# A change to a kernel

A Trainium2 kernel in raw Bass. Each change is traced through the code before it is run; then its result is given, and at the end why.

## The inputs

From the reference program:

~~~python
D_MODEL = 2048
BATCH = 1
SEQ = 512
DEPTH = 1
HEAD_DIM = 64
N_HEADS_A = 16
N_HEADS_B = 16
N_KV_B = 2
REP_B = N_HEADS_B // N_KV_B
D_A = N_HEADS_A * HEAD_DIM
D_B = N_HEADS_B * HEAD_DIM
D_KV_B = N_KV_B * HEAD_DIM
D_MIX = D_A + D_B
IN_COLS = 3 * D_A + D_B + 2 * D_KV_B
N_ALIBI = N_HEADS_A + N_HEADS_B
DILATED_CFG = ((128, 1), (512, 4), (2048, 16))
SWA_WINDOW = 128
BLK = 128
D_FF = -(-(8 * D_MODEL) // (3 * 256)) * 256
EPS = 1e-6
kernel_name = "hybrid_dilated_swa_sink_alibi"
_drawn_inputs = setup_inputs
def setup_inputs(seed: int = 0) -> dict:
    key = jax.random.key(seed)
    ks = jax.random.split(key, 12)
    f32 = jnp.float32
    x = jax.random.normal(ks[0], (BATCH, SEQ, D_MODEL), f32)
    attn_norm = 1.0 + 0.05 * jax.random.normal(ks[1], (DEPTH, D_MODEL), f32)
    w_in = jax.random.normal(ks[2], (DEPTH, D_MODEL, IN_COLS), f32) * D_MODEL ** -0.5
    sinks = 0.5 * jax.random.normal(ks[3], (DEPTH, N_HEADS_B), f32)
    out_norm_a = 1.0 + 0.05 * jax.random.normal(ks[4], (DEPTH, D_A), f32)
    out_norm_b = 1.0 + 0.05 * jax.random.normal(ks[5], (DEPTH, D_B), f32)
    w_out = jax.random.normal(ks[6], (DEPTH, D_MIX, D_MODEL), f32) * D_MIX ** -0.5
    ffn_norm = 1.0 + 0.05 * jax.random.normal(ks[7], (DEPTH, D_MODEL), f32)
    w_gate = jax.random.normal(ks[8], (DEPTH, D_MODEL, D_FF), f32) * D_MODEL ** -0.5
    w_up = jax.random.normal(ks[9], (DEPTH, D_MODEL, D_FF), f32) * D_MODEL ** -0.5
    w_down = jax.random.normal(ks[10], (DEPTH, D_FF, D_MODEL), f32) * D_FF ** -0.5
    final_norm = 1.0 + 0.05 * jax.random.normal(ks[11], (D_MODEL,), f32)
    return {"x": x, "attn_norm": attn_norm, "w_in": w_in, "sinks": sinks,
            "out_norm_a": out_norm_a, "out_norm_b": out_norm_b, "w_out": w_out,
            "ffn_norm": ffn_norm, "w_gate": w_gate, "w_up": w_up, "w_down": w_down,
            "final_norm": final_norm}
def setup_inputs(seed=0):
    import zlib
    import numpy as np
    out = dict(_drawn_inputs(seed))
    spreads = {}
    factors = {}
    for name, (base, spread) in spreads.items():
        noise = np.random.default_rng([zlib.crc32(name.encode()), seed]).standard_normal(out[name].shape)
        drawn = base * np.exp(spread * noise) if base else spread * noise
        out[name] = __import__('jax').numpy.asarray(drawn.astype(out[name].dtype))
    for name, factor in factors.items():
        out[name] = (out[name] * factor).astype(out[name].dtype)
    return out
~~~

## The kernel

This version passes the check below. Parts that the changes do not touch are left out, as marked.

~~~python
import numpy as np
import concourse.bass as bass
from concourse import mybir
from concourse.alu_op_type import AluOpType as ALU
ACT = mybir.ActivationFunctionType
AX_X = mybir.AxisListType.X
F32 = mybir.dt.float32
F32R = mybir.dt.float32r
BYTES = 4
P = 128
SEQ = 512
D = 2048
DH = 64
HEADS = 16
D_A = HEADS * DH
D_KV = 2 * DH
IN_COLS = 3 * D_A + D_A + 2 * D_KV
FF = 5632
EPS = 1e-6
NT = SEQ // P
KD = D // P
NC = D // SEQ
PAIRS = HEADS // 2
RING = 4
AHEAD = RING - 1
UNIT = 512
WINDOW = 128
BIG = 1.0e30
FLOOR = 3.0e38
U_KVB = 0
U_PAIR = 8
U_OUT = U_PAIR + 16 * PAIRS
U_DOWN = U_OUT + 64
TILES = FF // P
CHUNK = 8
CHUNKS = (TILES - 4) // CHUNK
U_LAST = U_DOWN + 4 * CHUNK * CHUNKS
G_MIX = 8
G_DOWN = G_MIX + NC
TAKEN_MIX = 4 * G_DOWN
TAKEN_DOWN = TAKEN_MIX + 16 * CHUNKS
DOUBLES = KD // 4
QUAD = 7
HALF = SEQ // 2
RING_T = 3
ALL_T = DOUBLES * TILES
FIRST = [(0, 0), (0, 1), (0, 2), (1, 0), (1, 1), (1, 2), (0, 3), (1, 3)]
MIX_PLACE = (1, 3, 2, 0)
LOOP_G = 6
BANK_Q, BANK_K, BANK_V = 0, 1, 4
BANK_S = (2, 3)
BANK_PT, BANK_O = 5, 7
BANK_G = (0, 4, 6, 1)
BANK_X = (2, 3, 5, 7)
BANK_SET = (BANK_G, BANK_X)
X_PARTS = ((0, 1), (1, 2), (2, 3), (3, 4), (4, 5), (5, 6), (6, 8), (8, 10), (10, 12), (12, 14), (14, 16))
X_ORDER = ("x0", "w0", "x1", "x2", "x3", "w1", "x4", "x5", "w2", "x6", "w3", "x7", "x8", "w4", "x9", "w5", "x10", "w6", "w7")
HEAD_START = (("h", 0), ("w", 0), ("h", 1), ("h", 2), ("h", 3), ("w", 1), ("h", 4), ("h", 5), ("w", 2), ("h", 6), ("h", 7),
              ("w", 3), ("h", 8), ("h", 9), ("w", 4), ("h", 10), ("h", 11), ("l", 0), ("w", 5), ("h", 12), ("h", 13), ("w", 6), ("h", 14),
              ("h", 15), ("l", 1), ("w", 7), ("w", 8), ("l", 2), ("r", 0), ("w", 9), ("l", 3), ("r", 1), ("w", 10), ("r", 2))
CB_KB, CB_VB = 32, 33
BANK_KB, BANK_VB = 2, 3
WARM = 12
FIRST_SQ = NT
LAST = [(t, n) for n in range(NC) for t in (0, 1)] + [(t, n) for t in (2, 3) for n in range(NC)]
LAST_BANK = (0, 4, 6, 1, 2, 3, 5, 7)
PRODUCTS = [(1, 6, 0, 0), (4, 0, 0, 1), (0, 4, 1, 0), (6, 3, 1, 1), (2, 5, 2, 0), (3, 1, 2, 1), (5, 2, 3, 0)]
BOTH, CROSS, OTHER, SPREAD = 0, 1, 2, 3
SEVEN = [(0, 4, 4), (6, 3, 5), (5, 2, 6), (2, 5, 1), (3, 1, 2), (1, 6, 0), (4, 0, 3)]
SEVEN_BANK = (0, 4, 6, 1, 2, 3, 5)
WIDE_ORDER = ((("both", 0, QUAD), ("low", 0, QUAD)), (("low", 0, QUAD), ("both", 0, QUAD)),
              (("both", 0, QUAD), ("low", 0, QUAD)), (("low", 0, 4), ("both", 0, QUAD), ("low", 4, QUAD)))
POSTS = 5
BANK_R2 = 7
SPREAD_T = 25
S_A = [(3, 2, 0, 0, 512, 768), (2, 3, 0, 0, 384, 384), (0, 3, 384, 0, 128, 0), (1, 2, 0, 0, 256, 128)]
S_B = [(0, 2, 0, 0, 128, 0), (1, 2, 128, 0, 256, 128), (2, 3, 0, 128, 256, 384), (3, 3, 256, 256, 256, 640)]
E_A = {b: (e, k0) for b, _, _, k0, _, e in S_A}
E_B = {b: (e, k0) for b, _, _, k0, _, e in S_B}
PT_A = [[(0, (0, 1, 2, 3), 0)], [(1, (1, 2, 3), 0), (3, (3,), 384)], [(2, (2, 3), 0)]]
PT_B = [[(0, (0, 1), 0), (1, (1, 2), 256)], [(2, (2, 3), 0), (3, (3,), 256)]]
ROUNDS = 10
HEAD = [("A", 0, 0), ("A", 1, 3), ("B", 0, 6), ("B", 1, 8)]
def build(nc, x, x_turned, gain_cols, w_in, sinks, w_out, w_gu, w_down, final_norm, c_dist, c_lnm, c_band, c_slope, c_ident, x_mid, gu_mid, out):
    spot = [(nc.sbuf_base + 63) // 64 * 64]
    def sb(name, shape, dt=F32, at=None):
        place = spot[0] if at is None else at
        size = int(np.prod(shape[1:])) * BYTES
        t = nc.alloc_sbuf_tensor_at(name, shape, dt, offset=place)
        if at is None:
            spot[0] = place + (size + 31) // 32 * 32
        assert place + size <= nc.sbuf_usable_end, name
        ends[name] = place + size
        return t
    ends = {}
    ident = sb("ident", [P, P])
    ones = sb("ones", [P, P])
    gains = sb("gains", [P, 2 * KD + 2 * PAIRS])
    sink = sb("sink", [P, HEADS])
    neg_sink = sb("neg_sink", [P, HEADS])
    slope = sb("slope", [P, 2 * HEADS])
    half = sb("half", [P, 8])
    tick = sb("tick", [P, 20])
    sums = sb("sums", [P, NT, NC])
    total = sb("total", [P, NT])
    mean = sb("mean", [P, 8])
    inv = sb("inv", [P, 8])
    neg_gain = sb("neg_gain", [P, KD])
    r2_sign = sb("r2_sign", [P, NT])
    place_w = spot[0]
    spot[0] += 1024
    raw = sb("raw", [P, RING, UNIT])
    w_hi = sb("w_hi", [P, RING, UNIT], F32R)
    w_lo = sb("w_lo", [P, RING, UNIT], F32R)
    place_x = spot[0]
    h_hi = sb("h_hi", [P, KD, SEQ], F32R)
    place_y = spot[0]
    h_lo = sb("h_lo", [P, KD, SEQ], F32R)
    place_o = spot[0]
    o_t = sb("o_t", [P, 2 * PAIRS, SEQ])
    place_g = spot[0]
    act_hi = sb("act_hi", [P, 4, SEQ], F32R)
    act_lo = sb("act_lo", [P, 4, SEQ], F32R)
    kb_all = sb("kb_all", [P, SEQ], at=place_g)
    vb_all = sb("vb_all", [P, NT, P], at=place_g + 2048)
    x_first = sb("x_first", [P, KD, SEQ], at=place_o)
    place_att = spot[0]
# ... lines 128 to 149 left out
    T_SIZE, RAW_SIZE, S_SIZE = 14336, 9216, 7168
# ... lines 151 to 174 left out
    junk_last = sb("junk_last", [P, SEQ], at=place_x)
# ... lines 176 to 180 left out
    down_hi = sb("down_hi", [P, CHUNK, SEQ], F32R, at=place_s)
    down_lo = sb("down_lo", [P, CHUNK, SEQ], F32R, at=place_s + 16384)
    x_res = sb("x_res", [P, NT, D], at=place_s + 32768)
    g_fin = sb("g_fin", [P, D], at=place_att)
    o_fin = sb("o_fin", [P, NC, SEQ], at=place_att + 8192)
    last_hi = sb("last_hi", [P, 12, SEQ], F32R, at=place_att + 16384)
    last_lo = sb("last_lo", [P, 12, SEQ], F32R, at=place_att + 40960)
    bank = [nc.alloc_psum_tensor(f"bank{i}", [P, 512], F32) for i in range(8)]
    def sem(name):
        return nc.alloc_semaphore(name)
# ... lines 191 to 197 left out
    sq_done, total_done, mean_done, inv_done = sem("sq_done"), sem("total_done"), sem("mean_done"), sem("inv_done")
# ... lines 199 to 213 left out
    grp_ready, grp_taken, y_done = sem("grp_ready"), sem("grp_taken"), sem("y_done")
# ... lines 215 to 226 left out
    scaled, stored = sem("scaled"), sem("stored")
    last_ready, gained, scaled_act = sem("last_ready"), sem("gained"), sem("scaled_act")
    w_out2 = w_out[0]
    w_down2 = w_down[0]
    x2, out2 = x[0], out[0]
    G_ATTN, G_FFN, G_OUT = 0, KD, 2 * KD
    block = nc.Block()
    block.__enter__()
    def col_in(kind, p):
        return {"q": 0, "k": PAIRS, "v": 2 * PAIRS, "qb": 3 * PAIRS}[kind] + p
    def ahead(v4, s):
        return (v4, AHEAD) if s == 0 else (v4 + 1, s - 1)
    def x_part(k):
        return next(i for i, (k0, k1) in enumerate(X_PARTS) if k0 <= k < k1)
    def mix_bank(n, q):
        return bank[BANK_SET[n % 2][q]]
    def last_weights(n, k):
        if n == 0:
            return w_hi[:, k, :], w_lo[:, k, :]
        return last_hi[:, 4 * n + k - 4, :], last_lo[:, 4 * n + k - 4, :]
    def mix_act(k):
        return (act_hi[:, k, :], act_lo[:, k, :]) if k < 4 else (act2_hi[:, k - 4, :], act2_lo[:, k - 4, :])
    def with_bank(blocks, i):
        return max(j for j, b in enumerate(blocks) if b[1] == blocks[i][1]) + 1
    def wait_group(eng, group, t, last_unit):
        if t < NT - 1:
            eng.wait_ge(grp_ready, 3 * group + t + 1)
        else:
            eng.wait_ge(w_used, last_unit + 1)
    def place_of(i, j):
        return FIRST[j] if isinstance(i, int) and i == 0 and j < 8 else (LOOP_G * i + j // DOUBLES, j % DOUBLES)
    def used_by(i, gj):
        return (7, 8)[gj] if isinstance(i, int) and i == 0 and gj < 2 else 4 * (LOOP_G * i + gj) + 4
    def taken_by(i, gj):
        g = LOOP_G * i + gj
        return 4 * (g + 1) if isinstance(g, int) and g < 2 else 14 * g - 6
    def half_banks(gj, which):
        return bank[BANK_SET[gj % 2][which]][:, :].rearrange("p (a c) -> p a c", c=HALF)
    def double_loads(r, g, d):
        four = t_raw[r][:, :, :, :].rearrange("p a q c -> p (a q c)")
        for i, at in ((0, 0), (1, 7 * HALF)):
            yield (four[:, at:at + SEQ], w_gu[bass.ds(g, 1), d, i, :, :].rearrange("o p c -> (o p) c"))
    @block.sync
    def _(sp):
        def load(u4, s, src, first=False):
            if not first:
                sp.wait_ge(w_lo_done, 4 * u4 - 3 + s)
            sp.dma_start(raw[:, s, :], src).then_inc(raw_loaded[s], 16)
        def tall(cb, j):
            return w_in[bass.ds(cb, 1), j, :, :].rearrange("o p c -> (o p) c")
# ... lines 277 to 295 left out
        def load_double(i, j):
            r = j % RING_T
            g, d = place_of(i, j)
            loads = list(double_loads(r, g, d))
            sp.wait_ge(t_lo_done, 24 * i + j - 2)
            for dst, src in loads:
                sp.dma_start(dst, src).then_inc(t_loaded[r], 16)
        sp.wait_ge(w_lo_done, U_DOWN)
        for dst, src in double_loads(2, 0, 2):
            sp.dma_start(dst, src).then_inc(t_loaded[2], 16)
        for j in range(3, 8):
            load_double(0, j)
# ... lines 308 to 310 left out
        def load_gu(i, k):
            src = gu_mid[bass.ds(8 * i + k, 1), :, :].rearrange("o p c -> p (o c)")
            if isinstance(i, int) and i < 2:
                sp.wait_ge(gu_stored, 16 * (8 * i + k + 1))
            if not (isinstance(i, int) and i == 0):
                sp.wait_ge(act_lo_done, 16 + 8 * (i - 1) + k + 1)
            sp.dma_start(gu_s[k][:, :, :].rearrange("p a c -> p (a c)"), src).then_inc(gu_loaded[k], 16)
        def load_down(i, s):
            n, k = s // 8, s % 8
            load(U_DOWN // 4 + 8 * i + s // 4, s % 4, w_down2[bass.ds(i * 1024 + P * k, P), 512 * n:512 * (n + 1)])
        sp.wait_ge(rbc_ready, 2)
        load_gu(0, 0)
        sp.wait_ge(t_lo_done, ALL_T - 2)
        for s in range(4):
            load_down(0, s)
        for k in (1, 2):
            sp.wait_ge(t_lo_done, ALL_T - 1)
            load_gu(0, k)
        for k in (3, 4):
            sp.wait_ge(t_lo_done, ALL_T)
            load_gu(0, k)
        for s in range(4, 32):
            load_down(0, s)
            if 4 <= s < 7:
                sp.wait_ge(t_used, ALL_T)
                load_gu(0, s + 1)
            if s in (8, 11, 18, 25):
                n = (8, 11, 18, 25).index(s)
                sp.wait_ge(x_spilled[n], 16)
                sp.dma_start(x_res[:, :, 512 * n:512 * (n + 1)],
                             x_mid[:, 512 * n:512 * (n + 1)].rearrange("(t p) c -> p t c", p=P)).then_inc(x_back[n], 16)
            if 16 <= s < 24:
                load_gu(1, s - 16)
        sp.wait_ge(gu_stored, 16 * TILES)
        with sp.Fori(1, CHUNKS - 1) as i:
            for s in range(32):
                load_down(i, s)
                if 8 <= s < 16:
                    load_gu(i + 1, s - 8)
        for s in range(32):
            load_down(CHUNKS - 1, s)
            if 8 <= s < 12:
                load_gu(CHUNKS, s - 8)
        for n in range(NC):
            for k in range(4):
                load(U_LAST // 4 + n, k, w_down2[FF - 512 + P * k:FF - 512 + P * (k + 1), 512 * n:512 * (n + 1)])
        for t in range(NT - 1):
            sp.wait_ge(scaled, t + 1)
            sp.dma_start(out2[P * t:P * (t + 1), :], x_res[:, t, :]).then_inc(stored, 16)
        sp.wait_ge(scaled, NT)
        sp.dma_start(out2[P * (NT - 1):SEQ, 0:D // 2], x_res[:, NT - 1, 0:D // 2]).then_inc(stored, 16)
        sp.wait_ge(stored, 16 * (NT + 1))
    @block.tensor
    def _(pe):
        def three(out_ap, st_hi, st_lo, mv_hi, mv_lo, start, stop):
            nc.tensor.matmul(out_ap, st_hi, mv_hi, start=start, stop=False, skip_group_check=True)
            nc.tensor.matmul(out_ap, st_lo, mv_hi, start=False, stop=False, skip_group_check=True)
            return nc.tensor.matmul(out_ap, st_hi, mv_lo, start=False, stop=stop, skip_group_check=True)
        def turn_mix(n):
            pe.wait_ge(grp_taken, 4 * (G_MIX + n) + 4)
            for q in range(NT):
                b = mix_bank(n, q)
                for t in range(NT):
                    mm = nc.tensor.transpose(b[:, P * t:P * (t + 1)], x_mix[n][:, t, P * q:P * (q + 1)], ident[:, :])
                mm.then_inc(xt_ready, 1)
        def spread_r(wide, count, b):
            pe.wait_ge(wide_done, count)
            for t in range(NT):
                mm = nc.tensor.matmul(bank[b][:, P * t:P * (t + 1)], wide[:, t, :], ident[:, :], start=True, stop=True)
            mm.then_inc(rbc_ready, 1)
        def tall_unit(u4, j, b, hh, hl):
            pe.wait_ge(w_lo_done, 4 * u4 + j + 1)
            for k in range(4):
                ws = slice(P * k, P * (k + 1))
                mm = three(bank[b][:, :], w_hi[:, j, ws], w_lo[:, j, ws], hh[:, 4 * j + k, :], hl[:, 4 * j + k, :],
                           j == 0 and k == 0, j == 3 and k == 3)
            mm.then_inc(w_used, 1)
        def first_unit(m):
            j = m // 2
            pe.wait_ge(w_lo_done, m + 1)
            for k in range(4):
                ws = slice(P * k, P * (k + 1))
                if m % 2 == 0:
                    pe.wait_ge(xt_lo_done, 4 * j + k + 1)
                mm = three(bank[(BANK_KB, BANK_VB)[m % 2]][:, :], w_hi[:, m % 4, ws], w_lo[:, m % 4, ws],
                           h_hi[:, 4 * j + k, :], h_lo[:, 4 * j + k, :], j == 0 and k == 0, j == 3 and k == 3)
            mm.then_inc(w_used, 1)
        def wide_products(t, b, ah, al, k, slot, first, last):
            ts = slice(P * t, P * (t + 1))
            nc.tensor.matmul(b[:, :], ah[:, ts], w_hi[:, slot, :], start=first, stop=False, skip_group_check=True)
            nc.tensor.matmul(b[:, :], ah[:, ts], w_lo[:, slot, :], start=False, stop=False, skip_group_check=True)
            return nc.tensor.matmul(b[:, :], al[:, ts], w_hi[:, slot, :], start=False, stop=last, skip_group_check=True)
        def out_unit(g, s):
# ... lines 404 to 407 left out
            for t in range(NT):
                if k == 0 and g + n > 0:
                    pe.wait_ge(grp_taken, 16 * g + 4 * n + t - 3)
                elif k == 0:
                    pe.wait_ge(acc_taken, 2 + 4 * PAIRS if BANK_G[t] == BANK_K else 1 + 4 * PAIRS)
# ... lines 413 to 416 left out
        def mix_unit(n, k):
# ... lines 418 to 421 left out
            for t in range(NT):
                if k == 0 and n == 0:
                    pe.wait_ge(grp_taken, 4 * (G_MIX - 1) + t + 1)
                elif k == 0 and n > 1:
                    pe.wait_ge(s_raw_done, 10 * (n - 1))
# ... lines 427 to 467 left out
        def down_unit(i, s):
            n, k = s // 8, s % 8
            group = G_DOWN + 4 * i + n
            pe.wait_ge(w_lo_done, U_DOWN + 32 * i + s + 1)
            if n == 0:
                pe.wait_ge(act_lo_done, 16 + 8 * i + k + 1)
            for t in range(NT):
                if k == 0 and isinstance(i, int) and i == 0 and n == 0:
                    pe.wait_ge(bank_taken, taken_by(0, TILES - 2) + 2 * (t + 1))
                elif k == 0 and isinstance(i, int) and i == 0 and n == 1:
                    pe.wait_ge(bank_taken, taken_by(0, TILES - 1))
                elif k == 0:
                    pe.wait_ge(grp_taken, 4 * group + t - 7)
                mm = wide_products(t, mix_bank(n, t), down_hi[:, k, :], down_lo[:, k, :], k, k % 4, k == 0, k == 7)
                if k == 7 and t < NT - 1:
                    mm.then_inc(grp_ready, 1)
            mm.then_inc(w_used, 1)
        def scores(a, h, blocks):
            kind, odd, _ = HEAD[h]
            q, kh, kl = q_both[kind][odd], k_both[kind][odd], k_lo[kind][odd]
            for b, bk, c0, k0, keys, _ in blocks:
                qs, ks, s = slice(P * b, P * (b + 1)), slice(k0, k0 + keys), bank[bk][:, c0:c0 + keys]
                nc.tensor.matmul(s, q[:, qs], kh[:, ks], start=True, stop=False, skip_group_check=True)
                nc.tensor.matmul(s, q[:, qs], kl[:, ks], start=False, stop=True,
                                 skip_group_check=True).then_inc(s_ready, 1)
# ... lines 493 to 521 left out
        def turn_v():
            for t in range(NT):
                mm = nc.tensor.transpose(bank[BANK_O][:, P * t:P * (t + 1)], proj[0][:, P * t:P * (t + 1)], ident[:, :])
            return mm
# ... lines 526 to 638 left out
        pe.wait_ge(s_raw_done, 30)
        for j in range(ALL_T):
            g, d = place_of(0, j)
            if g < 2:
                pe.wait_ge(s_lo_done, 2 * d + 2)
            if g < 2:
                double(j)
            else:
                double_wide(j)
            if j == 0:
                turn_mix(NC - 1)
            if j == SPREAD_T:
                pe.wait_ge(bank_taken, 8)
                spread_r(r2_wide, 2, BANK_R2)
        for s in range(32):
            down_unit(0, s)
        with pe.Fori(1, CHUNKS) as i:
            for s in range(32):
                down_unit(i, s)
        for m, (t, n) in enumerate(LAST):
            if m % 2 and m < 8:
                continue
            todo = [(m, t), (m + 1, t + 1)] if m < 8 else [(m, t)]
            for k in range(4):
                if m < 8:
                    pe.wait_ge(w_lo_done, U_LAST + 4 * n + k + 1)
                if m == 0:
                    pe.wait_ge(act_lo_done, 16 + CHUNK * CHUNKS + k + 1)
                for mi, ti in todo:
                    if k == 0 and mi < 8:
                        pe.wait_ge(grp_taken, TAKEN_DOWN - 7 + mi if mi < 4 else TAKEN_DOWN)
                    elif k == 0:
                        pe.wait_ge(grp_taken, TAKEN_DOWN + mi - 7)
                    b, ts = bank[LAST_BANK[mi % 8]], slice(P * ti, P * (ti + 1))
                    wh, wl = last_weights(n, k)
                    mm = three(b[:, :], down_hi[:, k, ts], down_lo[:, k, ts], wh, wl, k == 0, k == 3)
                    if k == 3:
                        mm.then_inc(last_ready, 1)
    @block.scalar
    def _(act):
        def split(u4, s, wait_slot=True):
            act.wait_ge(raw_loaded[s], 16 * (u4 + 1))
            if wait_slot:
                act.wait_ge(w_used, 4 * u4 + s - 3)
            nc.scalar.activation(w_hi[:, s, :], raw[:, s, :], ACT.Copy).then_inc(w_hi_done, 1)
        def x_high(k):
            act.wait_ge(x_loaded[x_part(k)], 16)
            nc.scalar.activation(h_hi[:, k, :], x_first[:, k, :], ACT.Copy,
                                 scale=gains[:, G_ATTN + k:G_ATTN + k + 1]).then_inc(xt_hi_done, 1)
        def x_square(src, n, out_ap, before):
            for t in range(NT):
                if before + 4 * n + t > 0:
                    act.wait_ge(sq_done, before + 4 * n + t)
                nc.scalar.activation(out_ap, src[:, t, :], ACT.Square,
                                     accum_out=sums[:, t, n:n + 1]).then_inc(sq_done, 1)
        def q_high(kind, src, count, done):
            act.wait_ge(acc_taken, count)
            for h in range(2):
                own = slice(DH * h, DH * (h + 1))
                nc.scalar.activation(q_both[kind][h][own, :], src[own, :], ACT.Copy).then_inc(done, 1)
        def k_high(count, swap):
            act.wait_ge(acc_taken, count)
            for h in range(2):
                own, to = slice(DH * h, DH * (h + 1)), 1 - h if swap else h
                nc.scalar.activation(k_both["A"][h][DH * to:DH * (to + 1), :], proj[1][own, :],
                                     ACT.Copy).then_inc(ka_hi_done, 1)
        def exps(a, h, blocks, i0):
            kind = HEAD[h][0]
            if i0 == 0 and not (isinstance(a, int) and a == 0 and h < 2):
                act.wait_ge(pt_ready, ROUNDS * a + (-2, 0, 3, 6)[h])
            for i, (b, bk, c0, _, keys, e) in enumerate(blocks):
# ... lines 710 to 714 left out
                nc.scalar.activation(probs[h % 2][:, e:e + keys], bank[bk][:, c0:c0 + keys], ACT.Exp,
                                     bias=low[:, col], scale=-1.0, accum_out=den[:, col]).then_inc(exp_done, 1)
            if kind == "B":
                nc.scalar.activation(sink_exp[:, 4 * h - 8:4 * h - 4], low[:, 4 * h:4 * h + 4], ACT.Exp,
                                     bias=sink[:, bass.ds(2 * a + h - 2, 1)], scale=1.0).then_inc(sink_done, 1)
        def pt_high(a, h, r):
            kind, _, r0 = HEAD[h]
            n = P * sum(len(q) for _, q, _ in (PT_A if kind == "A" else PT_B)[r])
            act.wait_ge(pt_ready, ROUNDS * a + r0 + r + 1)
            if not (isinstance(a, int) and a == 0 and r0 + r < 2):
                act.wait_ge(pv_done, ROUNDS * a + r0 + r - 1)
            nc.scalar.activation(pt_hi[:, (r0 + r) % 2, 0:n], bank[BANK_PT][:, 0:n], ACT.Copy).then_inc(pt_hi_done, 1)
        def o_lower(a, h):
            odd = HEAD[h][1]
            own, other = slice(DH * odd, DH * (odd + 1)), slice(DH * (1 - odd), DH * (2 - odd))
            act.wait_ge(pv_done, ROUNDS * a + (3, 6, 8, 10)[h])
            if not (isinstance(a, int) and a == 0 and h < 2):
                act.wait_ge(o_taken, 4 * a + h - 1)
            nc.scalar.activation(o_low[own, :], bank[BANK_O][other, :], ACT.Copy).then_inc(o_low_done, 1)
        def o_square(a, j):
            act.wait_ge(o_taken, 4 * a + 2 * j + 2)
            if not (isinstance(a, int) and a == 0 and j == 0):
                act.wait_ge(sq_added, 2 * a + j)
            nc.scalar.activation(squares[:, :], o_t[:, bass.ds(PAIRS * j + a, 1), :].rearrange("p o c -> p (o c)"),
                                 ACT.Square).then_inc(o_sq_done, 1)
        def kv_high(kv):
            own = slice(DH * kv, DH * (kv + 1))
# ... lines 742 to 745 left out
            for h in range(2):
                nc.scalar.activation(k_both["B"][0][DH * h:DH * (h + 1), :], kb_all[own, :], ACT.Copy).then_inc(kb_hi_done, 1)
            if kv == 0:
                act.wait_ge(vbt_ready, 1)
                nc.scalar.activation(vb_all[:, :, :].rearrange("p t c -> p (t c)"), bank[BANK_O][:, :],
                                     ACT.Copy).then_inc(vb_all_done, 1)
                act.wait_ge(vb_all_done, 1)
            else:
                act.wait_ge(pv_done, ROUNDS * 4)
            for h in range(2):
                nc.scalar.activation(v_both["B"][:, :, 3 * h, :], vb_all[:, :, own], ACT.Copy).then_inc(vb_hi_done, 1)
        def attend(s, a):
            if s == 0 and not (isinstance(a, int) and a == 0):
# ... lines 759 to 795 left out
        def pair(p, a):
            for s in range(16):
                split(*ahead(U_PAIR // 4 + 4 * p + s // 4, s % 4))
                attend(s, a)
                if s == 1:
                    q_high("B", proj[1], 4 * p + 2, qb_hi_done)
                if s == 5:
                    act.wait_ge(s_ready, 16 * a + 8)
                    q_high("A", proj[0], 4 * p + 3, qa_hi_done)
                if s in (9, 10):
                    k_high(4 * p + 4, s == 10)
        def square_row(t):
            act.wait_ge(row_loaded[t], 16)
            nc.scalar.activation(x_row[t][:, :], x_row[t][:, :], ACT.Square, accum_out=sums[:, t, 0:1]).then_inc(sq_done, 1)
        def pair_0():
            for s in range(16):
                split(*ahead(U_PAIR // 4 + s // 4, s % 4))
                if s == 0:
                    square_row(3)
                if s == 10:
                    kv_high(0)
                if s == 11:
                    q_high("A", proj[0], 3, qa_hi_done)
                if s in (13, 14):
                    k_high(4, s == 14)
# ... lines 821 to 842 left out
        def act_high(g, k):
            act.wait_ge(o_taken, (14, 30, 16, 32)[g])
            if g == 3:
                act.wait_ge(ssq_ready, 1)
            dst = act_hi if g < 3 else act2_hi
            nc.scalar.activation(dst[:, k, :], o_t[:, 4 * g + k, :], ACT.Copy,
                                 scale=gains[:, G_OUT + 4 * g + k:G_OUT + 4 * g + k + 1]).then_inc(act_hi_done, 1)
        def s_high(j):
            act.wait_ge(s_sum_done, 3 * (j + 1))
            nc.scalar.activation(s_hi[j], s_raws[j == 5][:, 2:9, :], ACT.Copy).then_inc(s_hi_done, 1)
# ... lines 853 to 867 left out
        def spill_mix(n):
            act.wait_ge(grp_taken, 4 * (G_MIX + n) + 4)
            act.dma_start(x_mid[:, 512 * n:512 * (n + 1)].rearrange("(t p) c -> p t c", p=P), x_mix[n][:, :, :]).then_inc(x_spilled[n], 16)
        def t_high(i, j):
            r = j % RING_T
            act.wait_ge(t_sum_done, 2 * (24 * i + j) + 2)
            if not (isinstance(i, int) and i == 0 and j < RING_T):
                act.wait_ge(t_used, 24 * i + j - 2)
            nc.scalar.activation(t_hi[r][:, :, :, :].rearrange("p a q c -> p (a q c)"),
                                 t_raw[r][:, 1:8, :, :].rearrange("p a q c -> p (a q c)"), ACT.Copy).then_inc(t_hi_done, 1)
        def slots_free(i, gj, stored_too):
            g = LOOP_G * i + gj
            act.wait_ge(post_done, POSTS * g)
            if stored_too:
                act.wait_ge(gu_stored, 16 * g)
        def take_halves(gj):
            act.wait_ge(t_used, used_by(0, gj))
            if gj == 0:
                act.wait_ge(s_sum_done, 3 * 8)
            else:
                act.wait_ge(x_spilled[NC - 1], 16)
                act.wait_ge(sq_done, FIRST_SQ + 16)
            for which, slots in ((BOTH, slice(0, 4, 3)), (CROSS, slice(4, 6)), (OTHER, slice(1, 3)), (SPREAD, slice(6, 7))):
                b = half_banks(gj, which)
                if which == SPREAD:
                    b = b[:, 0:1, :]
                nc.scalar.activation((part, part_low)[gj][:, slots, :], b, ACT.Copy).then_inc(bank_taken, 1)
# ... lines 895 to 937 left out
        for n in range(NC):
            for k in range(8):
# ... lines 940 to 963 left out
                if n == 3 and k == 2:
                    act.wait_ge(x_spilled[2], 16)
                    act.wait_ge(xt_ready, 12)
                    act.wait_ge(sq_done, FIRST_SQ + 12)
                    for dst, src in double_loads(1, 0, 1):
                        act.dma_start(dst, src).then_inc(t_loaded[1], 16)
# ... lines 970 to 987 left out
        def six_groups(i):
            for j in range(8, 32):
# ... lines 990 to 997 left out
                if first and j == SPREAD_T + 3:
                    act.wait_ge(rbc_ready, 2)
                    nc.scalar.activation(r2_bc[:, :], bank[BANK_R2][:, :], ACT.Copy).then_inc(rbc_done, 1)
        six_groups(0)
        with act.Fori(1, 7) as i:
            six_groups(i)
        def silu(i, k):
            act.wait_ge(gs_done, 8 * i + k + 1)
            nc.scalar.activation(gu_s[k][:, 0, :], gu_s[k][:, 0, :], ACT.Silu).then_inc(silu_done, 1)
        def down_high(i, k):
            act.wait_ge(act_done, 8 * i + k + 1)
            if isinstance(i, int) and i == 0:
                act.wait_ge(t_used, ALL_T - 2)
            else:
                act.wait_ge(w_used, U_DOWN + 32 * (i - 1) + 24 + k + 1)
            nc.scalar.activation(down_hi[:, k, :], gu_s[k][:, 0, :], ACT.Copy).then_inc(act_hi_done, 1)
        def ahead_down(i, s):
            split(U_DOWN // 4 + 8 * i + (s + AHEAD) // 4, (s + AHEAD) % 4)
        def down(i, next_tiles):
            first = isinstance(i, int) and i == 0
            for s in range(32):
# ... lines 1019 to 1029 left out
                if first and s == 10:
                    act.dma_start(g_fin[:, :], final_norm.partition_broadcast(P)).then_inc(gfin_loaded, 16)
        act.wait_ge(t_used, ALL_T - 2)
        silu(0, 0)
# ... lines 1034 to 1041 left out
        silu(0, 2)
        silu(0, 3)
        down(0, CHUNK)
        with act.Fori(1, CHUNKS - 1) as i:
            down(i, CHUNK)
        down(CHUNKS - 1, 4)
        def squares_of(m0, count):
            for m in range(m0, m0 + count):
                t, n = LAST[m]
                act.wait_ge(grp_taken, TAKEN_DOWN + m + 1)
                act.wait_ge(sq_done, FIRST_SQ + 16 + m)
                nc.scalar.activation(junk_last[:, :], x_res[:, t, 512 * n:512 * (n + 1)], ACT.Square,
                                     accum_out=sums[:, t, n:n + 1]).then_inc(sq_done, 1)
        split(U_LAST // 4, AHEAD)
        done = 0
        for j in range(4, 16):
            act.wait_ge(raw_loaded[j % 4], 16 * (U_LAST // 4 + j // 4 + 1))
            nc.scalar.activation(last_hi[:, j - 4, :], raw[:, j % 4, :], ACT.Copy).then_inc(w_hi_done, 1)
            if j in (9, 13):
                squares_of(done, 2)
                done += 2
        squares_of(done, 16 - done)
        act.wait_ge(inv_done, 7)
        act.wait_ge(gained, NC)
        nc.scalar.activation(x_res[:, NT - 1, D // 2:D], o_fin[:, 2:4, :].rearrange("p a c -> p (a c)"), ACT.Copy,
                             scale=inv[:, NT - 1:NT]).then_inc(scaled_act, 1)
        act.wait_ge(scaled_act, 1)
        act.dma_start(out2[P * (NT - 1):SEQ, D // 2:D], x_res[:, NT - 1, D // 2:D]).then_inc(stored, 16)
    @block.vector
    def _(dve):
        def split(u4, s):
            dve.wait_ge(w_hi_done, 4 * u4 + s + 1)
            nc.vector.tensor_tensor(w_lo[:, s, :], raw[:, s, :], w_hi[:, s, :].bitcast(F32), ALU.subtract).then_inc(w_lo_done, 1)
        def x_low(k):
            dve.wait_ge(xt_hi_done, k + 1)
            nc.vector.scalar_tensor_tensor(h_lo[:, k, :], x_first[:, k, :], gains[:, G_ATTN + k:G_ATTN + k + 1],
                                           h_hi[:, k, :].bitcast(F32), ALU.mult, ALU.subtract).then_inc(xt_lo_done, 1)
        def low_half(dst, src, hi, q, count, done):
            dve.wait_ge(q, count)
            nc.vector.tensor_tensor(dst, src, hi.bitcast(F32), ALU.subtract).then_inc(done, 1)
        def q_low(kind, src, q, count, done):
            dve.wait_ge(q, count)
            for h in range(2):
                own, other = slice(DH * h, DH * (h + 1)), slice(DH * (1 - h), DH * (2 - h))
                b = q_both[kind][h]
                nc.vector.tensor_tensor(b[other, :], src[own, :], b[own, :].bitcast(F32), ALU.subtract).then_inc(done, 1)
        def row_means(count):
            dve.wait_ge(sq_done, FIRST_SQ + 16 * (count - 1))
            nc.vector.tensor_reduce(total[:, :], sums[:, :, 0:1 if count == 1 else NC], AX_X, ALU.add).then_inc(total_done, 1)
            dve.wait_ge(total_done, count)
            nc.vector.tensor_scalar(mean[:, 0:NT], total[:, :], 1.0 / D, EPS, ALU.mult, ALU.add).then_inc(mean_done, 1)
        def widen_r(wide, scale):
            for t in range(NT):
                ins = nc.vector.tensor_scalar(wide[:, t, :], ones[:, :], scale[:, t:t + 1], None, ALU.mult)
            ins.then_inc(wide_done, 1)
        def take(dst, b, factor, used):
            dve.wait_ge(w_used, used)
            nc.vector.scalar_tensor_tensor(dst, bank[b][:, :], factor, r_bc[:, :], ALU.mult, ALU.mult).then_inc(acc_taken, 1)
        def set_bias(a, h):
            kind, odd, _ = HEAD[h]
            col = slope[:, bass.ds((0 if kind == "A" else HEADS) + 2 * a + odd, 1)]
            if kind == "A":
                nc.vector.scalar_tensor_tensor(bias[:, :], dist[:, :], col, lnm[:, :], ALU.mult, ALU.subtract).then_inc(bias_done, 1)
            else:
                nc.vector.tensor_scalar(bias[:, 0:2 * P], band[:, :], col, None, ALU.mult).then_inc(bias_done, 1)
        def lows(a, h, blocks, i0):
            kind = HEAD[h][0]
# ... lines 1109 to 1121 left out
        def denominators(a, h):
            four = slice(4 * h, 4 * h + 4)
            dve.wait_ge(exp_done, 16 * a + 4 * h + 4)
            if h >= 2:
                dve.wait_ge(sink_done, 2 * a + h - 1)
                nc.vector.tensor_tensor(den[:, four], den[:, four], sink_exp[:, 4 * h - 8:4 * h - 4], ALU.add).then_inc(den_done, 1)
                dve.wait_ge(den_done, 2 * a + h - 1)
            nc.vector.reciprocal(inv_den[:, four], den[:, four]).then_inc(inv_den_done, 1)
        def pt_low(a, h, r):
            kind, _, r0 = HEAD[h]
            n = P * sum(len(q) for _, q, _ in (PT_A if kind == "A" else PT_B)[r])
            buf = (r0 + r) % 2
            low_half(pt_lo[:, buf, 0:n], bank[BANK_PT][:, 0:n], pt_hi[:, buf, 0:n], pt_hi_done, ROUNDS * a + r0 + r + 1, pt_lo_done)
        def take_o(a, h):
            odd = HEAD[h][1]
            own = slice(DH * odd, DH * (odd + 1))
            dve.wait_ge(o_low_done, 4 * a + h + 1)
            nc.vector.tensor_tensor(o_t[own, bass.ds(PAIRS * (h // 2) + a, 1), :].rearrange("p o c -> p (o c)"),
                                    bank[BANK_O][own, :], o_low[own, :], ALU.add).then_inc(o_taken, 1)
        def kv_low(kv):
            own, other = slice(DH * kv, DH * (kv + 1)), slice(DH * (1 - kv), DH * (2 - kv))
            low_half(k_lo["B"][kv][own, :], kb_all[own, :], k_both["B"][0][own, :], kb_hi_done, 2 * kv + 2, kb_lo_done)
            dve.wait_ge(kb_lo_done, 2 * kv + 1)
            nc.vector.tensor_copy(k_lo["B"][1 - kv][other, :], k_lo["B"][kv][own, :].bitcast(F32)).then_inc(kb_lo_done, 1)
            for h in range(2):
                low_half(v_both["B"][:, :, 1 + h, :], vb_all[:, :, own], v_both["B"][:, :, 3 * h, :], vb_hi_done, 2 * kv + h + 1, vb_lo_done)
# ... lines 1148 to 1192 left out
        def k_lower(p):
            for h in range(2):
                own = slice(DH * h, DH * (h + 1))
                low_half(k_lo["A"][h][own, :], proj[1][own, :], k_both["A"][h][own, :], ka_hi_done,
                         4 * p + h + 1, ka_lo_done)
# ... lines 1198 to 1268 left out
        def act_low(g, k):
            dst, hi = (act_lo, act_hi) if g < 3 else (act2_lo, act2_hi)
            dve.wait_ge(act_hi_done, 4 * g + k + 1)
            nc.vector.scalar_tensor_tensor(dst[:, k, :], o_t[:, 4 * g + k, :],
                                           gains[:, G_OUT + 4 * g + k:G_OUT + 4 * g + k + 1],
                                           hi[:, k, :].bitcast(F32), ALU.mult, ALU.subtract).then_inc(act_lo_done, 1)
        def add_out(g, n):
            for t in range(NT):
                wait_group(dve, 4 * g + n, t, U_OUT + 16 * g + 4 * n + 3)
                b, yt = bank[BANK_G[t]][:, :], y_a[:, t, 512 * n:512 * (n + 1)]
                if g == 0:
                    nc.vector.tensor_copy(yt, b).then_inc(grp_taken, 1)
                else:
                    nc.vector.tensor_tensor(yt, b, yt, ALU.add).then_inc(grp_taken, 1)
        def add_mix(n):
            for t in range(NT):
                wait_group(dve, G_MIX + n, t, U_OUT + 32 + 8 * n + 7)
                xt = x_mix[n][:, t, :]
                nc.vector.scalar_tensor_tensor(xt, mix_bank(n, t)[:, :], inv[:, 4 + t:5 + t], xt, ALU.mult, ALU.add).then_inc(grp_taken, 1)
        def add_a(n):
            dve.wait_ge(inv_done, 2)
            dve.wait_ge(x_again[n], 16)
            dve.wait_ge(grp_taken, 16 + 4 * n + NT)
            for t in range(NT):
                xt = x_mix[n][:, t, :]
                nc.vector.scalar_tensor_tensor(xt, y_a[:, t, 512 * n:512 * (n + 1)], inv[:, t:t + 1], xt,
                                               ALU.mult, ALU.add).then_inc(y_done, 1)
        def s_sums(j):
            dve.wait_ge(s_raw_done, 5 * (j + 1))
            nc.vector.tensor_tensor(s_raws[j == 5][:, 3:5, :], s_raws[j == 5][:, 1:9:7, :], s_raws[j == 5][:, 0:1, :].broadcast_to([P, 2, HALF]), ALU.add).then_inc(s_sum_done, 1)
            nc.vector.tensor_tensor(s_raws[j == 5][:, 5:7, :], s_raws[j == 5][:, 7:9, :], s_raws[j == 5][:, 0:2, :], ALU.subtract).then_inc(s_sum_done, 1)
            dve.wait_ge(s_sum_done, 3 * j + 2)
            nc.vector.scalar_tensor_tensor(s_raws[j == 5][:, 7, :], s_raws[j == 5][:, 8, :], -1.0, s_raws[j == 5][:, 7, :], ALU.mult, ALU.subtract).then_inc(s_sum_done, 1)
        def s_low(j):
            dve.wait_ge(s_hi_done, j + 1)
            nc.vector.tensor_tensor(s_lo[j], s_raws[j == 5][:, 2:9, :], s_hi[j].bitcast(F32), ALU.subtract).then_inc(s_lo_done, 1)
        def t_sums(i, j):
            r = j % RING_T
            x = t_raw[r][:, :, :, :].rearrange("p a q c -> p a (q c)")
            dve.wait_ge(t_loaded[r], 32 * (8 * i + j // RING_T + 1))
            nc.vector.tensor_tensor(x[:, 2:6, :].rearrange("p (a b) c -> p a b c", b=2),
                                    x[:, 0:9:8, :].unsqueeze(2).broadcast_to([P, 2, 2, HALF]),
                                    x[:, 1:8:6, :].unsqueeze(1).broadcast_to([P, 2, 2, HALF]), ALU.add).then_inc(t_sum_done, 1)
            nc.vector.tensor_tensor(x[:, 6, :], x[:, 7, :], x[:, 1, :], ALU.subtract).then_inc(t_sum_done, 1)
        def t_low(i, j):
            r = j % RING_T
            dve.wait_ge(t_hi_done, 24 * i + j + 1)
            nc.vector.tensor_tensor(t_lo[r][:, :, :, :].rearrange("p a q c -> p (a q c)"),
                                    t_raw[r][:, 1:8, :, :].rearrange("p a q c -> p (a q c)"),
                                    t_hi[r][:, :, :, :].rearrange("p a q c -> p (a q c)").bitcast(F32), ALU.subtract).then_inc(t_lo_done, 1)
# ... lines 1319 to 1425 left out
        def gate_scaled(i, k):
            dve.wait_ge(gu_loaded[k], 16 * (i + 1))
            nc.vector.tensor_tensor(gu_s[k][:, 0, :], gu_s[k][:, 0, :], r2_bc[:, :], ALU.mult).then_inc(gs_done, 1)
        def gate_times_up(i, k):
            dve.wait_ge(silu_done, 8 * i + k + 1)
            nc.vector.tensor_tensor(gu_s[k][:, 0, :], gu_s[k][:, 0, :], gu_s[k][:, 1, :], ALU.mult).then_inc(act_done, 1)
        def down_low(i, k):
            low_half(down_lo[:, k, :], gu_s[k][:, 0, :], down_hi[:, k, :], act_hi_done, 16 + 8 * i + k + 1, act_lo_done)
        def ahead_down(i, s):
            split(U_DOWN // 4 + 8 * i + (s + AHEAD) // 4, (s + AHEAD) % 4)
        def add_down(i, n, t):
            cols = slice(512 * n, 512 * (n + 1))
            if isinstance(i, int) and i == 0:
                dve.wait_ge(x_back[n], 16)
            wait_group(dve, G_DOWN + 4 * i + n, t, U_DOWN + 32 * i + 8 * n + 7)
            nc.vector.scalar_tensor_tensor(x_res[:, t, cols], mix_bank(n, t)[:, :], r2_sign[:, t:t + 1], x_res[:, t, cols],
                                           ALU.mult, ALU.add).then_inc(grp_taken, 1)
        def down(i, next_tiles):
            first = isinstance(i, int) and i == 0
# ... lines 1445 to 1487 left out
        dve.wait_ge(gfin_loaded, 16)
        def add_last(m):
            t, n = LAST[m]
            cols = slice(512 * n, 512 * (n + 1))
            dve.wait_ge(last_ready, m + 1)
            nc.vector.scalar_tensor_tensor(x_res[:, t, cols], bank[LAST_BANK[m % 8]][:, :], r2_sign[:, t:t + 1], x_res[:, t, cols],
                                           ALU.mult, ALU.add).then_inc(grp_taken, 1)
            if t == NT - 1:
                dve.wait_ge(grp_taken, TAKEN_DOWN + m + 1)
                nc.vector.tensor_tensor(o_fin[:, n, :], x_res[:, t, cols], g_fin[:, cols], ALU.mult).then_inc(gained, 1)
        def finish_mean(t, squares_done):
            dve.wait_ge(sq_done, FIRST_SQ + 16 + squares_done)
            nc.vector.tensor_reduce(total[:, t:t + 1], sums[:, t, :], AX_X, ALU.add).then_inc(total_done, 1)
            dve.wait_ge(total_done, 3 + t)
            nc.vector.tensor_scalar(mean[:, t:t + 1], total[:, t:t + 1], 1.0 / D, EPS, ALU.mult, ALU.add).then_inc(mean_done, 1)
        def finish_rows(t):
            dve.wait_ge(inv_done, 4 + t)
            nc.vector.scalar_tensor_tensor(x_res[:, t, :], x_res[:, t, :], inv[:, t:t + 1], g_fin[:, :],
                                           ALU.mult, ALU.mult).then_inc(scaled, 1)
        m = 0
        for j in range(4, 16):
            dve.wait_ge(w_hi_done, U_LAST + j + 1)
            nc.vector.tensor_tensor(last_lo[:, j - 4, :], raw[:, j % 4, :], last_hi[:, j - 4, :].bitcast(F32), ALU.subtract).then_inc(w_lo_done, 1)
            if j in (7, 11, 15):
                add_last(m)
                add_last(m + 1)
                m += 2
        add_last(6)
        add_last(7)
        finish_mean(0, 8)
        finish_mean(1, 8)
        add_last(8)
        add_last(9)
        finish_rows(0)
        add_last(10)
        add_last(11)
        finish_rows(1)
        finish_mean(2, 12)
        add_last(12)
        finish_rows(2)
        for m in range(13, 16):
            add_last(m)
        finish_mean(3, 16)
        dve.wait_ge(inv_done, 7)
        dve.wait_ge(gained, NC)
        nc.vector.tensor_scalar(x_res[:, NT - 1, 0:D // 2], o_fin[:, 0:2, :].rearrange("p a c -> p (a c)"),
                                inv[:, NT - 1:NT], None, ALU.mult).then_inc(scaled, 1)
    @block.gpsimd
    def _(pool):
        def invert(count, cols):
            pool.wait_ge(mean_done, count)
            nc.gpsimd.tensor_tensor(inv[:, cols], mean[:, cols], half[:, cols], ALU.pow).then_inc(inv_done, 1)
        def scale_rows(a, h):
            pool.wait_ge(inv_den_done, 4 * a + h + 1)
            nc.gpsimd.tensor_tensor(tick[:, 16 + h:17 + h], half[:, 0:1], half[:, 0:1], ALU.add)
            for b, _, _, _, keys, e in (S_A if HEAD[h][0] == "A" else S_B):
                row = probs[h % 2][:, e:e + keys]
                nc.gpsimd.tensor_scalar(row, row, inv_den[:, 4 * h + b:4 * h + b + 1], 1.0, ALU.mult, ALU.mult).then_inc(p_ready, 1)
        def add_squares(a, j):
            s = sq_sum["AB"[j]][:, :]
            pool.wait_ge(o_sq_done, 2 * a + j + 1)
            nc.gpsimd.tensor_tensor(s, s, squares[:, :], ALU.add).then_inc(sq_added, 1)
        def attend(a):
            if not (isinstance(a, int) and a == 0):
                add_squares(a - 1, 1)
            scale_rows(a, 0)
            scale_rows(a, 1)
            scale_rows(a, 2)
            scale_rows(a, 3)
            add_squares(a, 0)
        nc.gpsimd.memset(ones[:, :], 1.0).then_inc(ones_done, 1)
        nc.gpsimd.memset(half[:, :], -0.5).then_inc(ones_done, 1)
        for kind in "AB":
            nc.gpsimd.memset(sq_sum[kind][:, :], 0.0).then_inc(zero_done, 1)
        pool.wait_ge(ones_done, 2)
        pool.wait_ge(zero_done, 2)
        pool.wait_ge(row_loaded[NT - 1], 16)
        nc.gpsimd.dma_start(ident[:, :], c_ident).then_inc(ident_loaded, 16)
        for dst, src in ((dist, c_dist), (lnm, c_lnm), (band, c_band), (slope, c_slope), (sink, sinks[0, :].partition_broadcast(P))):
            nc.gpsimd.dma_start(dst[:, :], src).then_inc(consts_loaded, 16)
        invert(1, slice(0, NT))
        attend(0)
        with pool.Fori(1, PAIRS) as a:
            attend(a)
        add_squares(PAIRS - 1, 1)
        invert(2, slice(0, 2 * NT))
        def store_gu(g):
            pool.wait_ge(post_done, POSTS * (g + 1))
            z = part_low if g == 1 else part
            nc.gpsimd.dma_start(gu_mid[g, :, :], z[:, 0:4, :].rearrange("p a c -> p (a c)")).then_inc(gu_stored, 16)
        for g in range(TILES):
            store_gu(g)
            if g == 1:
                invert(3, slice(0, NT))
        for t in range(NT):
            invert(4 + t, slice(t, t + 1))
    block.__exit__(None, None, None)
def constants():
# ... lines 1586 to 1594 left out
    slope = np.tile(np.concatenate([s[0::2], s[1::2]])[None, :], (P, 1)).astype(np.float32)
    return {"c_dist": dist, "c_lnm": lnm, "c_band": band, "c_slope": np.ascontiguousarray(slope),
            "c_ident": np.eye(P, dtype=np.float32)}
INPUTS = ["x", "sinks", "w_out", "w_down", "final_norm"]
def laid_out(inputs):
    x, w_in = np.asarray(inputs["x"]), np.asarray(inputs["w_in"])
    cols = [np.asarray(inputs[name])[0].reshape(-1, P).T for name in ("attn_norm", "ffn_norm", "out_norm_a", "out_norm_b")]
    w_in = w_in[0].reshape(4, 4, P, IN_COLS // P, P).transpose(3, 0, 2, 1, 4).reshape(IN_COLS // P, 4, P, 4 * P)
    w_gu = np.stack([np.asarray(inputs[name])[0].reshape(DOUBLES, 4, P, TILES, P) for name in ("w_gate", "w_up")])
    w_gu = w_gu.transpose(4, 1, 0, 3, 2, 5).reshape(TILES, DOUBLES, 2, P, 4 * P)
    return {"w_gu": np.ascontiguousarray(w_gu), "x_turned": np.ascontiguousarray(x[0].T), "gain_cols": np.ascontiguousarray(np.concatenate(cols, axis=1)),
            "w_in": np.ascontiguousarray(w_in)}
def kernel(**inputs):
# ... lines 1608 to 1614 left out
    for name, a in given.items():
        arrays[f"in_{name}"] = a
        args[name] = nc.dram_tensor(f"in_{name}", a.shape, mybir.dt.from_np(a.dtype), kind="ExternalInput").ap()
    args["x_mid"] = nc.dram_tensor("x_mid", (SEQ, D), F32, kind="Internal").ap()
    args["gu_mid"] = nc.dram_tensor("gu_mid", (TILES, P, 2 * SEQ), F32, kind="Internal").ap()
    args["out"] = nc.dram_tensor("out_x", (1, SEQ, D), F32, kind="ExternalOutput").ap()
# ... lines 1621 to 1624 left out
~~~

## The check

Each version is built for the chip and then run in the instruction-level simulator with its race detector on. The run must end, and the outputs must be finite and agree with the reference within bounds. A version can fail by a data race, a semaphore race, a deadlock, NaN or inf, wrong values, a read of memory that it has not written, or a refusal by the build. The simulator fills memory that was never written with NaN and refuses most reads of bytes that still belong to an earlier tile. The race detector takes semaphore waits and drains, with what follows from them, as order. Queue order serves between TensorE's matmuls and transposes, except in the row-tile case below; on another engine it does not order a compute instruction's write after an earlier compute instruction's read, whatever the distance. It also counts as data races, when nothing orders them, two engines on one PSUM bank and 32-partition quadrant, reads included; two matmuls from different row tiles of one tiling mode into one bank and quadrant; and two Pool instructions in which different Q7 cores both read or both write the same 16 partitions, the cores being counted from each operand's start partition. A wait on an engine's compute instruction covers its earlier compute instructions. Most reads of SBUF or PSUM bytes last written under another tensor's name are refused, padding included.

## Change 1, to the kernel above

~~~diff
--- before.py
+++ after.py
@@ -61,6 +61,7 @@
 CB_KB, CB_VB = 32, 33
 BANK_KB, BANK_VB = 2, 3
 WARM = 12
+DVE_COLS = 1280
 FIRST_SQ = NT
 LAST = [(t, n) for n in range(NC) for t in (0, 1)] + [(t, n) for t in (2, 3) for n in range(NC)]
 LAST_BANK = (0, 4, 6, 1, 2, 3, 5, 7)
@@ -103,6 +104,7 @@
     tick = sb("tick", [P, 20])
     sums = sb("sums", [P, NT, NC])
     total = sb("total", [P, NT])
+    tail = sb("tail", [P, 2])
     mean = sb("mean", [P, 8])
     inv = sb("inv", [P, 8])
     neg_gain = sb("neg_gain", [P, KD])
@@ -358,7 +360,7 @@
             sp.wait_ge(scaled, t + 1)
             sp.dma_start(out2[P * t:P * (t + 1), :], x_res[:, t, :]).then_inc(stored, 16)
         sp.wait_ge(scaled, NT)
-        sp.dma_start(out2[P * (NT - 1):SEQ, 0:D // 2], x_res[:, NT - 1, 0:D // 2]).then_inc(stored, 16)
+        sp.dma_start(out2[P * (NT - 1):SEQ, 0:DVE_COLS], x_res[:, NT - 1, 0:DVE_COLS]).then_inc(stored, 16)
         sp.wait_ge(stored, 16 * (NT + 1))
     @block.tensor
     def _(pe):
@@ -657,6 +659,16 @@
                 down_unit(i, s)
         for m, (t, n) in enumerate(LAST):
             if m % 2 and m < 8:
+                continue
+            if m == 15:
+                for i in range(2):
+                    pe.wait_ge(grp_taken, TAKEN_DOWN + m - 7 + i)
+                    for k in range(4):
+                        wh, wl = last_weights(n, k)
+                        ts, own = slice(P * t, P * (t + 1)), slice(HALF * i, HALF * (i + 1))
+                        mm = three(bank[LAST_BANK[(m + i) % 8]][:, 0:HALF], down_hi[:, k, ts], down_lo[:, k, ts],
+                                   wh[:, own], wl[:, own], k == 0, k == 3)
+                    mm.then_inc(last_ready, 1)
                 continue
             todo = [(m, t), (m + 1, t + 1)] if m < 8 else [(m, t)]
             for k in range(4):
@@ -1060,13 +1072,18 @@
             if j in (9, 13):
                 squares_of(done, 2)
                 done += 2
-        squares_of(done, 16 - done)
+        squares_of(done, 15 - done)
+        for i, to in enumerate((sums[:, NT - 1, NC - 1:NC], tail[:, 0:1])):
+            c0 = D - SEQ + HALF * i
+            act.wait_ge(grp_taken, TAKEN_DOWN + 16 + i)
+            act.wait_ge(sq_done, FIRST_SQ + 31 + i)
+            nc.scalar.activation(junk_last[:, 0:HALF], x_res[:, NT - 1, c0:c0 + HALF], ACT.Square, accum_out=to).then_inc(sq_done, 1)
         act.wait_ge(inv_done, 7)
-        act.wait_ge(gained, NC)
-        nc.scalar.activation(x_res[:, NT - 1, D // 2:D], o_fin[:, 2:4, :].rearrange("p a c -> p (a c)"), ACT.Copy,
+        act.wait_ge(gained, NC + 1)
+        nc.scalar.activation(x_res[:, NT - 1, DVE_COLS:D], o_fin[:, :, :].rearrange("p a c -> p (a c)")[:, DVE_COLS:D], ACT.Copy,
                              scale=inv[:, NT - 1:NT]).then_inc(scaled_act, 1)
         act.wait_ge(scaled_act, 1)
-        act.dma_start(out2[P * (NT - 1):SEQ, D // 2:D], x_res[:, NT - 1, D // 2:D]).then_inc(stored, 16)
+        act.dma_start(out2[P * (NT - 1):SEQ, DVE_COLS:D], x_res[:, NT - 1, DVE_COLS:D]).then_inc(stored, 16)
     @block.vector
     def _(dve):
         def split(u4, s):
@@ -1525,12 +1542,28 @@
         finish_mean(2, 12)
         add_last(12)
         finish_rows(2)
-        for m in range(13, 16):
-            add_last(m)
-        finish_mean(3, 16)
+        def add_half(i):
+            c0 = D - SEQ + HALF * i
+            xt = x_res[:, NT - 1, c0:c0 + HALF]
+            dve.wait_ge(last_ready, 16 + i)
+            nc.vector.scalar_tensor_tensor(xt, bank[LAST_BANK[(15 + i) % 8]][:, 0:HALF], r2_sign[:, NT - 1:NT], xt,
+                                           ALU.mult, ALU.add).then_inc(grp_taken, 1)
+            dve.wait_ge(grp_taken, TAKEN_DOWN + 16 + i)
+            nc.vector.tensor_tensor(o_fin[:, NC - 1, HALF * i:HALF * (i + 1)], xt, g_fin[:, c0:c0 + HALF], ALU.mult).then_inc(gained, 1)
+        add_last(13)
+        add_last(14)
+        add_half(0)
+        dve.wait_ge(sq_done, FIRST_SQ + 32)
+        nc.vector.tensor_reduce(total[:, 3:4], sums[:, 3, :], AX_X, ALU.add).then_inc(total_done, 1)
+        dve.wait_ge(total_done, 6)
+        nc.vector.tensor_scalar(tail[:, 1:2], total[:, 3:4], 1.0 / D, EPS, ALU.mult, ALU.add).then_inc(total_done, 1)
+        add_half(1)
+        dve.wait_ge(total_done, 7)
+        dve.wait_ge(sq_done, FIRST_SQ + 33)
+        nc.vector.scalar_tensor_tensor(mean[:, 3:4], tail[:, 0:1], 1.0 / D, tail[:, 1:2], ALU.mult, ALU.add).then_inc(mean_done, 1)
         dve.wait_ge(inv_done, 7)
-        dve.wait_ge(gained, NC)
-        nc.vector.tensor_scalar(x_res[:, NT - 1, 0:D // 2], o_fin[:, 0:2, :].rearrange("p a c -> p (a c)"),
+        dve.wait_ge(gained, NC + 1)
+        nc.vector.tensor_scalar(x_res[:, NT - 1, 0:DVE_COLS], o_fin[:, :, :].rearrange("p a c -> p (a c)")[:, 0:DVE_COLS],
                                 inv[:, NT - 1:NT], None, ALU.mult).then_inc(scaled, 1)
     @block.gpsimd
     def _(pool):
~~~

### Trace

1. The diff, hunk by hunk.
 - `DVE_COLS = 1280` is a new constant.
 - `tail = sb("tail", [P, 2])` is placed between `total` and `mean`.
 - SP: the last output store covers columns 0:1280 instead of 0:1024.
 - PE: m == 15 becomes two 256-column groups, in banks `LAST_BANK[7]` and `LAST_BANK[0]`. Touches `grp_taken`, `last_ready`.
 - ACT: `squares_of` stops at m = 14, then two half squares go into `sums[:, 3, 3]` and `tail[:, 0:1]`. The final scale and store cover 1280:2048. Touches `sq_done`, `gained`.
 - DVE: `add_half(0)`, a partial mean, `add_half(1)`, a final mean, and a wider final scale. Touches `total_done`, `mean_done`, `gained`, `grp_taken`.

2. Space. `tail` takes 8 bytes, rounded to 32. Up to `r2_sign` the sizes are 512+512+192+64+64+128+32+96+64+32+32(tail)+32+32+64+32 = 1888. Adding 1024 gives 2912. The three ring buffers add 24576: 27488. `h_hi`, `h_lo` and `o_t` add 98304: 125792. `act_hi` and `act_lo` add 16384: `place_att` is at 142176 from the start. `last_lo` ends at 142176+40960+24576 = 207712. The Trainium skill gives about 208 KiB usable, 212992, so 5280 bytes remain less the aligned base. The lines that fix `place_s` and the attention buffers are left out, so their ends cannot be totalled. Every overlay shown moves by the same 32 bytes, and 32-byte rounding keeps element alignment. Nothing printed overflows.

3. PE banks. `LAST` gives m 8..11 = (2, 0..3) and m 12..15 = (3, 0..3). m = 15 has t = 3, n = 3. For i = 0 the bank is `LAST_BANK[7]` = 7, last used by m = 7; the wait is `TAKEN_DOWN + 8`, met once m = 0..7 are taken. For i = 1 the bank is `LAST_BANK[0]` = 0, last used by m = 8; the wait is `TAKEN_DOWN + 9`, met once m = 8 is taken. Can PE write a bank while DVE reads it? DVE may be reading bank 5 (m = 14) or 7 (half 0) while PE writes 0, which are different banks. The increments of `grp_taken` for these takes arrive in order from DVE, so the counts name the right takes.

4. PE operands. `last_weights(3, k)` gives `last_hi[:, 8 + k, :]` and its low part, and m = 6 already waited for `U_LAST + 12 + k + 1`. `own` is 0:256 or 256:512; slicing an AP this way matches `ah[:, ts]` in `wide_products`. `three` starts at k == 0 and stops at k == 3. The Trainium skill (PSUM) says `first_mm` clears the bits of the whole bank over the written quadrants; no other group is open in bank 7 or 0 by then, so nothing is lost. Only columns 0:256 are later read, all written. `mm.then_inc` sits after the k loop: `last_ready` is 15 after m = 14, then 16, then 17.

5. DVE halves. `add_half(i)` waits `last_ready` 16 and 17, reads the same banks 7 and 0, and updates columns 1536:1792 and 1792:2048 of row tile 3. `add_last(14)` leaves `grp_taken` at TAKEN_DOWN+15; the halves give 16 and 17, and each product into `o_fin` waits for its own count. Is the earlier `add_down` write to those columns finished? PE waited for `TAKEN_DOWN` in the m < 8 groups, and `last_ready` 16 follows that. Ordered. Each DVE instruction has one PSUM tensor at most, and its writes go to SBUF.

6. ACT squares. After j = 9 and j = 13, `done` is 4, so `squares_of(4, 11)` covers m = 4..14. m = 14 waits `sq_done` FIRST_SQ+30 and raises it to +31. Half 0 waits for +31 and `grp_taken` +16, then gives +32. Half 1 waits for +32 and +17, then gives +33. These waits also order the repeated writes of `junk_last`. Could half 0 read columns that DVE is changing? `add_half(1)` touches only 1792:2048, half 0 reads 1536:1792. Disjoint. `accum_out` overwrites as in the earlier reuse of `sums[:, t, 0:1]`, so unwritten `tail` bytes are not added in.

7. Partial mean. The reduce waits for FIRST_SQ+32, so `sums[:, 3, 0:4]` holds m = 12, 13, 14 and half 0. `total_done` stands at 5 after `finish_mean(2, 12)`; the reduce makes it 6, which the next line awaits, and the `tensor_scalar` makes it 7. `tail[:, 1:2]` is thus written under its own name before the wait for 7. `tail[:, 0:1]` is covered by +33. The last instruction gives `tail0 / D + (total / D + EPS)`: the full mean plus EPS, with EPS once. Both SBUF inputs start at partition 0, in one quadrant.

8. Inversion. The final instruction is the seventh `mean_done`, as `finish_mean(3, 16)` was. Pool's `invert(7, ...)` then gives `inv_done` 7. An early reader of `mean[:, 3:4]` is `invert(3, ...)`; DVE has passed `inv_done` 6 in `finish_rows(2)`, which covers it. The intermediate value increments `total_done`, not `mean_done`, so Pool cannot start on it early.

9. A cycle? DVE stops for +32 before `add_half(1)`. ACT needs only `grp_taken` +16, already given by `add_half(0)`, and the earlier squares. PE's i = 1 needs only +9. ACT's half 1 needs +17, given before DVE waits for +33. The chain is acyclic.

10. Final scale. `gained` receives 3 from m = 12..14 and 2 from the halves: 5 = NC + 1. DVE writes `x_res` 0:1280 and ACT 1280:2048, disjoint. The moved split is column 1280, inside n = 2, whose square and gain product both read 1024:1536. Could DVE overwrite 1024:1280 while ACT still squares them? `inv_done` 7 follows `mean_done` 7, which follows DVE's wait for FIRST_SQ+33, so every square is complete. ACT's own write has the same chain, and `gained` 5 closes DVE's reads. Both read `o_fin` and `inv` only.

11. Stores. `scaled` reaches 4 with the last DVE write before SP stores 0:1280. `scaled_act` 1 precedes ACT's store of 1280:2048. The DRAM ranges are disjoint and cover 2048 columns. `stored` gets 16·3 + 16 + 16 = 80 = 16·(NT + 1).

12. Weighing. No step leaves a fault. The riskiest new access is DVE's write over columns 1024:1280, which ACT squares; `dve.wait_ge(sq_done, FIRST_SQ + 33)` ahead of `mean_done`, with `dve.wait_ge(inv_done, 7)`, closes it. The remaining doubt is the unseen part of the space total, where growth is 32 bytes. The forecast is a pass.

Verdict before the run: it passes the check (chance of passing: 93 in 100).

### Result

The version passed the check. It also gave the right result on a Trainium2 chip.

## Why change 1 passed

A near version failed with a data race:

~~~text
PsumBankConflict: PSUM bank conflict (core 0): DVE READ(bank7) and the earlier PE WRITE(bank7) both use PSUM bank 7, partitions 0-31, and nothing orders them: the earlier instruction is PE instruction #10476 and engine DVE is only synchronized with PE instructions through #10464.
Prior Instruction I-11064 :  PE Matmult out=[dt.float32@bank7_set+256:[[512, 128], [1, 256]]] in=[dt.float32r@last_lo_157_set+5888:[[6144, 128], [1, 256]], dt.float32r@down_hi_151_set+1920:[[4096, 128], [1, 128]]] start_tensor_calc=False stop_tensor_calc=True tile_size=(128, 128) tile_position=(0, 0)  update:S[last_ready]++1
[cut]
~~~

From that version to this one:

~~~diff
--- before.py
+++ after.py
@@ -662,11 +662,11 @@
                 continue
             if m == 15:
-                pe.wait_ge(grp_taken, TAKEN_DOWN + m - 7)
-                for half_cols in (slice(0, HALF), slice(HALF, SEQ)):
+                for i in range(2):
+                    pe.wait_ge(grp_taken, TAKEN_DOWN + m - 7 + i)
                     for k in range(4):
                         wh, wl = last_weights(n, k)
-                        ts = slice(P * t, P * (t + 1))
-                        mm = three(bank[LAST_BANK[m % 8]][:, half_cols], down_hi[:, k, ts], down_lo[:, k, ts],
-                                   wh[:, half_cols], wl[:, half_cols], k == 0 and half_cols.start == 0, k == 3)
+                        ts, own = slice(P * t, P * (t + 1)), slice(HALF * i, HALF * (i + 1))
+                        mm = three(bank[LAST_BANK[(m + i) % 8]][:, 0:HALF], down_hi[:, k, ts], down_lo[:, k, ts],
+                                   wh[:, own], wl[:, own], k == 0, k == 3)
                     mm.then_inc(last_ready, 1)
                 continue
@@ -1547,5 +1547,5 @@
             xt = x_res[:, NT - 1, c0:c0 + HALF]
             dve.wait_ge(last_ready, 16 + i)
-            nc.vector.scalar_tensor_tensor(xt, bank[LAST_BANK[7]][:, HALF * i:HALF * (i + 1)], r2_sign[:, NT - 1:NT], xt,
+            nc.vector.scalar_tensor_tensor(xt, bank[LAST_BANK[(15 + i) % 8]][:, 0:HALF], r2_sign[:, NT - 1:NT], xt,
                                            ALU.mult, ALU.add).then_inc(grp_taken, 1)
             dve.wait_ge(grp_taken, TAKEN_DOWN + 16 + i)
~~~

The place most likely to break is the hand-off of m = 15, now split so that DVE can take one half while PE computes the other. The rule is that two engines may not use one PSUM bank and 32-partition quadrant unordered, whatever the columns. It is stated by the check, by the message and by the Trainium skill's PSUM page.

The near version wrote both halves to `bank[LAST_BANK[m % 8]]`, bank 7. DVE's `dve.wait_ge(last_ready, 16 + i)` with i = 0 covers PE only through #10464. The conflicting write is #10476, twelve matmuls later, which is 4 k steps of 3. Its output is `bank7_set+256` and it carries the `last_ready` update, so it ends the second half. The DVE side is printed only as a read of bank 7. It is likely the first half's `scalar_tensor_tensor`.

Here `bank[LAST_BANK[(m + i) % 8]][:, 0:HALF]` puts half 0 in bank 7 and half 1 in bank 0, and DVE reads with the matching `(15 + i) % 8`. Bank 0 was last used by m = 8. `pe.wait_ge(grp_taken, TAKEN_DOWN + m - 7 + i)` asks for `TAKEN_DOWN + 9`, exactly the take of m = 8, before PE reuses it.

The trace in hindsight. Step 3 decided it: half 0 in bank 7 behind `TAKEN_DOWN + 8`, half 1 in bank 0 behind `TAKEN_DOWN + 9`, so PE fills 0 while DVE may read 7. Step 5 matched the DVE reads to those banks. Step 12 ranked the write over columns 1024:1280 as riskiest. That access is closed as stated, but the near run shows the bank split was the sharper risk. Recounted: 1888 bytes, 207712, `sq_done` offsets 31 to 33, `total_done` 5 to 7, `gained` 5 and `stored` 80 all agree. The space doubt in step 2 rested on left-out lines; the successful build settles it.

To carry over. When one matmul group is split so that another engine can read the first part early, check that the parts lie in different PSUM banks or different 32-partition quadrants, since disjoint columns of one bank and quadrant still conflict. Check too that the wait before each part counts the last take of that part's own bank.
